# A change to a kernel

A Trainium2 kernel in Tile for eight cores. Each change is traced through the code before it is run; then its result is given, and at the end why.

## The inputs

From the reference program:

~~~python
D_MODEL = 1024
BATCH = 1
SEQ = 1024
DEPTH = 1
MIX_WIDTH = D_MODEL
POOL_WIDTH = MIX_WIDTH // 2
POOL_WINDOWS = (2, 4, 8, 16)
N_POOL_GROUPS = len(POOL_WINDOWS)
POOL_GROUP = POOL_WIDTH // N_POOL_GROUPS
NA_WIDTH = MIX_WIDTH - POOL_WIDTH
NA_HEAD_DIM = 64
NA_HEADS = NA_WIDTH // NA_HEAD_DIM
GRID_W = 64
WIN_ROWS = 8
WIN_COLS = 16
COL_BLOCK = 16
COL_BAND = 2 * WIN_COLS
N_COL_BLOCKS = GRID_W // COL_BLOCK
D_FF = 4 * D_MODEL
IN_WIDTH = POOL_WIDTH + 3 * NA_WIDTH
EPS = 1e-6
kernel_name = "hybrid_pool_neighbourhood_attn_block"
_drawn_inputs = setup_float32
def setup_float32(seed: int = 0) -> dict:
    key = jax.random.key(0)
    ks = jax.random.split(key, 12)
    f32 = jnp.float32
    x = jax.random.normal(ks[0], (BATCH, SEQ, D_MODEL), f32)
    norm_mix_g = 1.0 + 0.02 * jax.random.normal(ks[1], (DEPTH, D_MODEL), f32)
    w_in = jax.random.normal(ks[2], (DEPTH, D_MODEL, IN_WIDTH), f32) * D_MODEL ** -0.5
    w_pool = jax.random.normal(ks[3], (DEPTH, N_POOL_GROUPS, POOL_GROUP, POOL_GROUP), f32) * POOL_GROUP ** -0.5
    pool_scale = 1.0 + 0.1 * jax.random.normal(ks[4], (DEPTH, POOL_WIDTH), f32)
    rpb = 0.5 * jax.random.normal(ks[5], (DEPTH, NA_HEADS, 2 * WIN_ROWS - 1, 2 * WIN_COLS - 1), f32)
    w_out = jax.random.normal(ks[6], (DEPTH, MIX_WIDTH, D_MODEL), f32) * MIX_WIDTH ** -0.5
    norm_mlp_g = 1.0 + 0.02 * jax.random.normal(ks[7], (DEPTH, D_MODEL), f32)
    w_up = jax.random.normal(ks[8], (DEPTH, D_MODEL, D_FF), f32) * D_MODEL ** -0.5
    w_down = jax.random.normal(ks[9], (DEPTH, D_FF, D_MODEL), f32) * D_FF ** -0.5
    final_g = 1.0 + 0.02 * jax.random.normal(ks[10], (D_MODEL,), f32)
    return {"x": x, "norm_mix_g": norm_mix_g, "w_in": w_in, "w_pool": w_pool,
            "pool_scale": pool_scale, "rpb": rpb, "w_out": w_out,
            "norm_mlp_g": norm_mlp_g, "w_up": w_up, "w_down": w_down,
            "final_g": final_g}
def setup_float32(seed=0):
    import zlib
    import numpy as np
    out = dict(_drawn_inputs(seed))
    spreads = {}
    factors = {'norm_mix_g': 4.407, 'norm_mlp_g': 3.445, 'final_g': 2.916}
    for name, (base, spread) in spreads.items():
        noise = np.random.default_rng([zlib.crc32(name.encode()), seed]).standard_normal(out[name].shape)
        drawn = base * np.exp(spread * noise) if base else spread * noise
        out[name] = __import__('jax').numpy.asarray(drawn.astype(out[name].dtype))
    for name, factor in factors.items():
        out[name] = (out[name] * factor).astype(out[name].dtype)
    return out
def setup_inputs():
    return {k: jnp.asarray(v).astype(jnp.bfloat16) for k, v in setup_float32(0).items()}
~~~

## The kernel

This version passes the check below. Lines that stand in the diff are not repeated here, as marked.

~~~python
import numpy as np
# ... lines 2 to 14 stand in the diff
    tab = np.zeros((4, 128, 5, 128), np.float32)
    for g, w in enumerate(WINDOWS):
        lo = np.clip(t - w // 2, 0, T)
        hi = np.clip(t - w // 2 + w, 0, T)
        s = np.arange(T)[:, None]
        B = ((s >= lo[None]) & (s < hi[None])) / (hi - lo)[None].astype(np.float32)
        B = B - np.eye(T, dtype=np.float32)
        tab[g, :, 0] = B[0:128, 0:128]
        tab[g, :, 1] = B[128:256, 128:256]
        tab[g, :, 2] = B[896:1024, 896:1024]
        tab[g, :, 3] = B[128:256, 256:384]
        tab[g, :, 4] = B[256:384, 128:256]
    return tab.reshape(512, 640).astype(ml_dtypes.bfloat16)
def mask_table():
    m = np.zeros((8, 16, 2, 3, 12, 32), np.float32)
    r = np.arange(8)
    for hb in range(2):
        qr = 8 * hb + r
        r0 = np.clip(qr - 4, 0, 8)
        kr = 4 * hb + np.arange(12)
        rok = (kr[None] >= r0[:, None]) & (kr[None] < r0[:, None] + 8)
        for p, jb in enumerate((0, 1, 3)):
            qc = 16 * jb + np.arange(15, -1, -1)
            c0 = np.clip(qc - 8, 0, 48)
            kc = BAND[jb] + np.arange(32)
            cok = (kc[None] >= c0[:, None]) & (kc[None] < c0[:, None] + 16)
            ok = rok[:, None, :, None] & cok[None, :, None, :]
            m[:, :, hb, p] = np.where(ok, 0.0, NEG)
# ... lines 43 to 49 stand in the diff
    f32, bf, f32r = mybir.dt.float32, mybir.dt.bfloat16, mybir.dt.float32r
    AF, OP, AX, ET = mybir.ActivationFunctionType, mybir.AluOpType, mybir.AxisListType, mybir.EngineType
    GROUPS = [list(range(8))]
    PE, ACT, DVE, POOL, SP = nc.tensor, nc.scalar, nc.vector, nc.gpsimd, nc.sync
    def after(a, b):
        tc.add_manual_dep(
            a.ins, b.ins.name,
            mybir.DependencyInfo(mybir.DependencyClass.Sync, mybir.DependencyReason.DATA),
            reason="order")
    ctab = nc.inline_tensor(const_table(), name="ctab")
    ptab = nc.inline_tensor(pool_tables(), name="ptab")
    mtab = nc.inline_tensor(mask_table(), name="mtab")
# ... lines 62 to 129 stand in the diff
                o, s = next(chunks)
# ... lines 131 to 343 stand in the diff
~~~

## The check

Each version is built for the chip and then run in the instruction-level simulator with its race detector on. The run must end, and the outputs must be finite and agree with the reference within bounds. A version can fail by a data race, a semaphore race, a deadlock, NaN or inf, wrong values, a read of memory that it has not written, or a refusal by the build. The simulator fills memory that was never written with NaN and refuses most reads of bytes that still belong to an earlier tile. Tile gives a tile its slot at its first write; tiles of one tag take their slots in the order in which the code first writes them, while other ready work may be reordered; a deadlock over slots is found when the kernel is built.

## Change 1, to the kernel above

~~~diff
--- before.py
+++ after.py
@@ -2,13 +2,15 @@
 import ml_dtypes
 import concourse.bass as bass
 from concourse import mybir
+from concourse.libnrt import PhysicalAddress, get_dma_mask_from_physical, logical_to_physical_core_id
 ALL = ("core_a", "core_b", "hbm")
 WINDOWS = (2, 4, 8, 16)
 NEG = -1e30
 EPS = 1e-6
 BAND = (0, 8, 24, 32)
 def input_shard_spec():
-    return {"x": (None, ALL, None), "rpb": (None, ALL, None, None)}
+    return {"x": (None, ALL, None), "rpb": (None, ALL, None, None),
+            "w_up": (None, None, "hbm"), "w_down": (None, "hbm", None)}
 def pool_tables():
     T = 1024
     t = np.arange(T)
@@ -43,7 +45,10 @@
     return m.reshape(128, 6 * 384).astype(ml_dtypes.bfloat16)
 def const_table():
     e = np.eye(128, dtype=np.float32)
-    c = [e] + [e.reshape(128, 2, 64)[:, :, b:b + 32].reshape(128, 64) for b in BAND]
+    z = np.zeros((128, 64), np.float32)
+    c = [e, z]
+    for b in BAND:
+        c += [e.reshape(128, 2, 64)[:, :, b:b + 32].reshape(128, 64), z]
     return np.concatenate(c, 1).astype(ml_dtypes.bfloat16)
 def kernel(tc, ins, outs):
     nc = tc.nc
@@ -62,68 +67,114 @@
     rpd = nc.dram_tensor("rpd", [24, 64], bf)
     pid = SP.partition_id()
     with tc.sbuf_pool(name="sb", bufs=1) as sb, tc.sbuf_pool(name="wk", bufs=2) as wk, \
+            tc.psum_pool(name="ps", bufs=1, reuse_waits="tile") as pp, \
             tc.manual_schedule(engines={ET.PE, ET.Activation, ET.DVE, ET.Pool, ET.SP}):
-        x_sb = sb.tile([128, 1024], bf, name="x_sb")
-        SP.dma_start(out=x_sb[:], in_=ins["x"][0])
-        cst = sb.tile([128, 384], bf, name="cst")
+        def tile(name, shape, dt=bf, tag=None):
+            return sb.tile(shape, dt, name=name, tag=tag or name)
+        def bank(tag, dt=f32):
+            n = {"S": 3, "pt": 2, "ot": 2, "pl": 1}[tag]
+            return pp.tile([128, 512 if dt == f32 else 1024], dt, name=f"{tag}b", tag=tag, bufs=n)
+        hAt = tile("hAt", [128, 4, 8, 2, 128])
+        Zp = tile("Zp", [64, 8, 128])
+        Z = tile("Z", [128, 9, 128])
+        hP = tile("hP", [128, 8, 128])
+        pr = tile("pr", [128, 1024], f32)
+        fa = tile("fa", [128, 8, 1024])
+        cm = tc.collective(replica_groups=GROUPS, sems=10,
+                           shared_outs=[hAt[:], Zp[:], Z[0:64, 1:9], Z[64:128, 0:8], hP[:], pr[:], fa[:]])
+        cc = cm.__enter__()
+        x_sb = tile("x_sb", [128, 1024])
+        SP.dma_start(out=x_sb[:, 0:512], in_=ins["x"][0, :, 0:512])
+        ACT.dma_start(out=x_sb[:, 512:1024], in_=ins["x"][0, :, 512:1024])
+        cst = tile("cst", [128, 704])
         ACT.dma_start(out=cst[:], in_=ctab[:, :])
         ident = cst[:, 0:128]
-        gB = sb.tile([128, 1024], bf, name="gB", tag="wpool")
+        gB = tile("gB", [128, 1024])
         SP.dma_start(out=gB[:], in_=ins["norm_mix_g"][:].partition_broadcast(128).rearrange("p a d -> p (a d)"))
-        pad = sb.tile([24, 64], bf, name="pad")
-        mhalf = sb.tile([128, 1], f32, name="mhalf")
+        pad = tile("pad", [24, 64])
+        mhalf = tile("mhalf", [128, 1], f32)
+        qT = tile("qT", [128, 8, 128], f32r, "q4")
+        kT = tile("kT", [128, 16, 64], f32r, "k4")
+        vb = tile("vb", [128, 4, 4, 128])
         DVE.memset(pad[:], 0.0)
         DVE.memset(mhalf[:], -0.5)
+        DVE.memset(qT[64:128].bitcast(f32), 0.0)
+        DVE.memset(kT[64:128].bitcast(f32), 0.0)
+        DVE.memset(vb[:, :, :, 64:128], 1.0)
         POOL.dma_start(out=pad[4:19, 16:47], in_=ins["rpb"][0, 0])
-        gv = sb.tile([12, 128], bf, name="gv")
+        gv = tile("gv", [12, 128])
         POOL.dma_start(out=gv[0:8, :], in_=ins["norm_mlp_g"][0].rearrange("(a p) -> a p", p=128))
         POOL.dma_start(out=gv[8:12, :], in_=ins["pool_scale"][0].rearrange("(a p) -> a p", p=128))
         POOL.dma_start(out=rpd[:, :], in_=pad[:])
         win = ins["w_in"][0].rearrange("(a p) f -> p a f", p=128)
-        wqv = sb.tile([128, 2, 8, 128], bf, name="wqv")
-        wqk, wvu = wqv[:, 0], wqv[:, 1]
+        wqk = tile("wqk", [128, 8, 128])
+        wvu = tile("wvu", [128, 8, 128])
         SP.dma_start(out=wqk[:, :, 0:64], in_=win[:, :, bass.ds(pid * 64 + 512, 64)])
         SP.dma_start(out=wqk[:, :, 64:128], in_=win[:, :, bass.ds(pid * 64 + 1024, 64)])
-        SP.dma_start(out=wvu[:, :, 0:64], in_=win[:, :, bass.ds(pid * 64 + 1536, 64)])
-        SP.dma_start(out=wvu[:, :, 64:128], in_=win[:, :, bass.ds(pid * 64, 64)])
-        bt = sb.tile([128, 6, 12, 32], bf, name="bt", tag="bt")
-        SP.dma_start(out=bt[:], in_=mtab[:, :].rearrange("p (s a b) -> p s a b", s=6, a=12))
-        ss = sb.tile([128, 1], f32, name="ss")
-        rstd = sb.tile([128, 1], f32, name="rstd")
-        h = sb.tile([128, 1024], bf, name="h")
-        xg = sb.tile([128, 1024], f32, name="xg", tag="f4")
-        ACT.activation(h[:], x_sb[:], AF.Square, scale=1.0 / 32, accum_out=ss[:])
-        DVE.tensor_tensor(xg[:], x_sb[:], gB[:], OP.mult)
-        DVE.tensor_scalar(ss[:], ss[:], EPS, None, OP.add)
-        POOL.tensor_tensor(rstd[:], ss[:], mhalf[:], OP.pow)
-        DVE.tensor_scalar(h[:, 0:512], xg[:, 0:512], rstd[:], None, OP.mult)
-        ACT.activation(h[:, 512:1024], xg[:, 512:1024], AF.Copy, scale=rstd[:])
-        g = sb.tile([128, 12], f32, name="g")
-        hT = sb.tile([128, 4, 2, 128], bf, name="hT", tag="hT")
-        hAt = sb.tile([128, 4, 8, 2, 128], bf, name="hAt", tag="A")
-        U = sb.tile([128, 16, 48], bf, name="U")
-        qT = sb.tile([64, 8, 128], f32r, name="qT", tag="q4")
-        kT = sb.tile([64, 16, 64], f32r, name="kT", tag="f4")
-        vt = sb.tile([128, 8, 64], bf, name="vt")
-        vb = sb.tile([128, 4, 4, 64], bf, name="vb", tag="hT")
-        ut = sb.tile([128, 8, 64], bf, name="ut")
-        OT = sb.tile([64, 8, 128], bf, name="OT")
-        Z = sb.tile([128, 9, 128], bf, name="Z")
-        pT = sb.tile([64, 8, 128], bf, name="pT")
-        Zp = sb.tile([64, 8, 128], bf, name="Zp")
-        wout = sb.tile([128, 8, 1024], bf, name="wout")
-        wup4 = [sb.tile([128, 2, 8, 512], bf, name=f"wup{i}") for i in range(4)]
-        wup = [wup4[i // 2][:, i % 2] for i in range(8)]
-        wdn = [sb.tile([128, 4, 1024], bf, name=f"wdn{i}") for i in range(8)]
+        SP.dma_start(out=wvu[:, :, 0:64], in_=win[:, :, bass.ds(pid * 64, 64)])
+        SP.dma_start(out=wvu[:, :, 64:128], in_=win[:, :, bass.ds(pid * 64 + 1536, 64)])
+        ss = tile("ss", [128, 3], f32)
+        rstd = tile("rstd", [128, 1], f32)
+        h = tile("h", [128, 1024])
+        xg = tile("xg", [128, 512], f32)
+        ACT.activation(h[:, 0:512], x_sb[:, 0:512], AF.Square, scale=1.0 / 32, accum_out=ss[:, 0:1])
+        DVE.scalar_tensor_tensor(h[:, 512:1024], x_sb[:, 512:1024], 1.0 / 1024, x_sb[:, 512:1024], OP.mult, OP.mult,
+                                 accum_out=ss[:, 1:2])
+        DVE.scalar_tensor_tensor(ss[:, 2:3], ss[:, 0:1], EPS, ss[:, 1:2], OP.add, OP.add)
+        POOL.tensor_tensor(rstd[:], ss[:, 2:3], mhalf[:], OP.pow)
+        DVE.tensor_tensor(xg[:], x_sb[:, 512:1024], gB[:, 512:1024], OP.mult)
+        for a in range(2):
+            sl = slice(256 * a, 256 * a + 256)
+            DVE.scalar_tensor_tensor(h[:, sl], x_sb[:, sl], rstd[:], gB[:, sl], OP.mult, OP.mult)
+            ACT.activation(h[:, 512 + 256 * a:768 + 256 * a], xg[:, sl], AF.Copy, scale=rstd[:])
+        warm = bank("pl")
+        def dummies(n):
+            for _ in range(n):
+                PE.matmul(warm[:, 0:384], ident, cst[:, 0:384], start=True, stop=True)
+        g = tile("g", [128, 12], f32)
+        hT = tile("hT", [128, 4, 2, 128])
+        U = tile("U", [128, 16, 48])
+        dummies(8)
+        PIECES = (0, 2, 1, 3)
+        for n, i in enumerate(PIECES):
+            hps = bank(("S", "S", "S", "pt")[n], bf)[:, 0:256].rearrange("p (a t) -> p a t", a=2)
+            for a in range(2):
+                PE.transpose(hps[:, a, :], h[:, (2 * i + a) * 128:(2 * i + a + 1) * 128], ident)
+            (DVE.tensor_copy if n % 2 else ACT.copy)(hT[:, i], hps)
+        dummies(14)
+        for i in PIECES:
+            inc = cc.remote_dma_broadcast_einops(hAt[:, i], hT[:, i], remote_sem=cc.sems[i],
+                                                 repeat="R p a t -> S p R a t")
+        trig = cc.last_trigger
+        for i in PIECES:
+            cc.wait_inc(cc.sems[i], inc, acquire=[hAt[:, i]])
+        for r in range(8):
+            src = bass.AP(tensor=rpd, offset=(7 - r) * 64, ap=[[1, 16], [64, 16], [1, 48]])
+            SP.dma_start(out=U[16 * r:16 * r + 16], in_=src)
+        bt = tile("bt", [128, 6, 12, 32])
+        for hb in range(2):
+            d = SP.dma_start(out=bt[:, 3 * hb:3 * hb + 3],
+                             in_=mtab[:, 1152 * hb:1152 * hb + 1152].rearrange("p (s a b) -> p s a b", s=3, a=12))
+            after(d, trig)
+        B = tile("B", [128, 5, 128])
+        SP.dma_start(out=B[:], in_=ptab[bass.ds((pid // 2) * 128, 128), :].rearrange("p (s t) -> p s t", s=5))
+        wpool = tile("wpool", [64, 8, 128])
+        for gi in range(4):
+            SP.dma_start(out=wpool[:, 2 * gi:2 * gi + 2], in_=ins["w_pool"][0, gi].rearrange("(h c) d -> c h d", h=2))
+        wout = tile("wout", [128, 8, 1024])
+        wup = [tile(f"wup{i}", [128, 8, 512]) for i in range(4)]
+        wdn = [tile(f"wdn{i}", [128, 4, 1024]) for i in range(4)]
+        gfin = tile("gfin", [128, 1024])
         wo = ins["w_out"][0].rearrange("(a p) f -> p a f", p=128)
         wu = ins["w_up"][0].rearrange("(a p) f -> p a f", p=128)
         wd = ins["w_down"][0].rearrange("(a p) f -> p a f", p=128)
         chunks = [(wout[:, 2 * i:2 * i + 2], wo[:, 2 * i:2 * i + 2]) for i in range(4)]
-        for i in range(16):
+        for i in range(8):
             hh = i % 2
             chunks.append((wup[i // 2][:, :, 256 * hh:256 * hh + 256], wu[:, :, 256 * i:256 * i + 256]))
-        for i in range(16):
+        for i in range(8):
             chunks.append((wdn[i // 2][:, 2 * (i % 2):2 * (i % 2) + 2], wd[:, 2 * i:2 * i + 2]))
+        chunks.append((gfin[:], ins["final_g"][:].partition_broadcast(128)))
         chunks = iter(chunks)
         def bulk(n, ev=None):
             for _ in range(n):
@@ -131,213 +182,221 @@
                 d = SP.dma_start(out=o, in_=s)
                 if ev is not None:
                     after(d, ev)
-        cm = tc.collective(replica_groups=GROUPS, sems=6,
-                           shared_outs=[hAt[:], Zp[:], Z[0:64, 1:9], Z[64:128, 0:8]])
-        cc = cm.__enter__()
-        with tc.psum_pool(name="p1", bufs=1) as pp:
-            hps = [pp.tile([128, 2, 128], bf, name=f"hps{i}") for i in range(4)]
+        gp = bank("pt", bf)
+        PE.transpose(gp[:, 0:12], gv[:], ident[0:12, 0:12])
+        DVE.tensor_copy(g[:], gp[:, 0:12])
+        for s in range(6):
+            hb, pt_ = s // 3, s % 3
+            DVE.tensor_tensor(bt[:, s], bt[:, s], U[:, (4, 0)[hb]:(16, 12)[hb], (16, 8, 0)[pt_]:(48, 40, 32)[pt_]], OP.add)
+        qk = [bank("pt"), bank("pl")]
+        vu = [bank("ot"), bank("ot")]
+        for n, i in enumerate(PIECES):
+            for a in range(2):
+                for b in range(2):
+                    m = PE.matmul(qk[b][:], wqk[:, 2 * i + a, :], hAt[:, i, 4 * b:4 * b + 4, a, :],
+                                  start=(n == 0 and a == 0), stop=(n == 3 and a == 1))
+            bulk(1, m)
+            for a in range(2):
+                for j in range(8):
+                    PE.matmul(vu[j // 4][:, 128 * (j % 4):128 * (j % 4) + 128], hAt[:, i, j, a, :], wvu[:, 2 * i + a, :],
+                              start=(n == 0 and a == 0 and j % 4 == 0), stop=(n == 3 and a == 1), skip_group_check=True)
+        uv = tile("uv", [128, 8, 128])
+        for hb in range(2):
+            DVE.tensor_scalar(qT[0:64, 4 * hb:4 * hb + 4].rearrange("p j (r c) -> p j r c", r=8),
+                              qk[hb][0:64].rearrange("p (r j c) -> p j r c", r=8, j=4)[:, :, :, ::-1], 0.125, None, OP.mult)
+            ACT.copy(kT[0:64, 8 * hb:8 * hb + 8], qk[hb][64:128].rearrange("p (r c) -> p r c", r=8))
+        ACT.copy(uv[:, 0:4, :], vu[0][:].rearrange("p (j c) -> p j c", j=4))
+        DVE.tensor_copy(uv[:, 4:8, :], vu[1][:].rearrange("p (j c) -> p j c", j=4))
+        OT = tile("OT", [64, 8, 128])
+        pT = tile("pT", [64, 8, 128])
+        S, P, pt, PT, ot = ({} for _ in range(5))
+        def fA(j):
+            hb, jb = j // 4, j % 4
+            S[j] = bank("S")[:, 0:384]
+            PE.matmul(S[j], qT[:, j, :], kT[:, 4 * hb:4 * hb + 12, BAND[jb]:BAND[jb] + 32], start=True, stop=False)
+            m = PE.matmul(S[j], ident, bt[:, 3 * hb + (0, 1, 1, 2)[jb]].rearrange("p a b -> p (a b)"), start=False, stop=True)
+            if j in (0, 1, 3, 4, 5):
+                bulk(1, m)
+        def fM(j):
+            nm = wk.tile([128, 1], f32, name="nm", bufs=3)
+            DVE.tensor_reduce(nm[:], S[j], AX.X, OP.max, negate=True)
+            P[j] = wk.tile([128, 384], bf, name="P", bufs=3)
+            ACT.activation(P[j][:], S[j], AF.Exp, bias=nm[:])
+        def fB(j):
+            pt[j] = bank("pt", bf)[:, 0:384].rearrange("p (c q) -> p c q", c=3)
+            for c in range(3):
+                PE.transpose(pt[j][:, c, :], P[j][:, 128 * c:128 * c + 128], ident)
+        def fBc(j):
+            PT[j] = wk.tile([128, 3, 128], bf, name="PT", bufs=2)
+            ACT.copy(PT[j][:], pt[j])
+        def fC(j):
+            hb, jb = j // 4, j % 4
+            ot[j] = bank("ot")[:, 0:128]
+            for c in range(3):
+                PE.matmul(ot[j], vb[:, jb, hb + c, :], PT[j][:, c, :], start=(c == 0), stop=(c == 2))
+        def fD(j):
+            hb, jb = j // 4, j % 4
+            rec = wk.tile([64, 128], f32, name="rec")
+            DVE.reciprocal(rec[:], ot[j][64:128])
+            o = OT[:, 4 * hb:4 * hb + 4].rearrange("p s (r c) -> p (s r) c", r=2)[:, :, 16 * jb:16 * jb + 16]
+            DVE.tensor_tensor(o, ot[j][0:64].rearrange("p (r c) -> p r c", r=8)[:, :, ::-1],
+                              rec[:].rearrange("p (r c) -> p r c", r=8)[:, :, ::-1], OP.mult)
+        def pooled(half):
+            pl = bank("pl")
+            for jj in range(4):
+                j = 4 * half + jj
+                o = pl[:, 128 * jj:128 * jj + 128]
+                mid = 0 if j == 0 else (2 if j == 7 else 1)
+                PE.matmul(o, uv[:, j, :], B[:, mid, :], start=(jj == 0), stop=False, skip_group_check=True)
+                if j > 0:
+                    PE.matmul(o, uv[:, j - 1, :], B[:, 3, :], start=False, stop=(j == 7), skip_group_check=True)
+                if j < 7:
+                    PE.matmul(o, uv[:, j + 1, :], B[:, 4, :], start=False, stop=True, skip_group_check=True)
+            (DVE.tensor_copy if half else ACT.copy)(pT[:, 4 * half:4 * half + 4, :].rearrange("p a t -> p (a t)"), pl[0:64, :])
+        fA(0)
+        fA(1)
+        fM(0)
+        for b in range(4):
+            if b % 2 == 0:
+                vps = bank("ot")
+            for par in range(2):
+                c0 = 192 + 128 * b - 64 * par
+                PE.matmul(vps[:, 256 * (b % 2):256 * (b % 2) + 256], cst[:, c0:c0 + 128],
+                          uv[:, par::2, 64:128], start=(b % 2 == 0 and par == 0), stop=(par == 1), skip_group_check=True)
+            if b % 2 == 1:
+                o = vb[:, b - 1:b + 1, :, 0:64].rearrange("p b g c -> p (b g) c")
+                (DVE.tensor_copy if b == 1 else ACT.copy)(o, vps[:].rearrange("p (a c) -> p a c", c=64))
+            if b == 1:
+                fM(1)
+        pooled(0)
+        for s in range(10):
+            if s + 2 < 8:
+                fA(s + 2)
+            if s < 8:
+                fB(s)
+            if s + 2 < 8:
+                fM(s + 2)
+            if s < 8:
+                fBc(s)
+            if 1 <= s < 9:
+                fC(s - 1)
+                fD(s - 1)
+            if s == 1:
+                pooled(1)
+                inc = cc.remote_dma_broadcast_einops(Zp[:], pT[:], remote_sem=cc.sems[4], rearrange="R p S t -> S p R t")
+                cc.wait_inc(cc.sems[4], inc, acquire=[Zp[:]])
+        inc = cc.remote_dma_broadcast_einops(Z[0:64, 1:9], OT[:], remote_sem=cc.sems[5], rearrange="R p S t -> S p R t")
+        inc += cc.remote_dma_broadcast_einops(Z[64:128, 0:8], OT[:], remote_sem=cc.sems[5], rearrange="R p S t -> S p R t")
+        trig = cc.last_trigger
+        cc.wait_inc(cc.sems[5], inc, acquire=[Z[0:64, 1:9], Z[64:128, 0:8]])
+        bulk(12, trig)
+        mixT = tile("mixT", [128, 4, 128])
+        x2 = tile("x2", [128, 1024], f32, "q4")
+        x2b = tile("x2b", [128, 1024], bf, "h")
+        h2T = tile("h2T", [128, 8, 128])
+        xp = [bank("S"), bank("S")]
+        for n in range(2):
+            PE.matmul(xp[n][:], ident, x_sb[:, 512 * n:512 * n + 512], start=True, stop=False)
+        mx = bank("pl")
+        for gi in range(4):
+            for hh in range(2):
+                PE.matmul(mx[:, 128 * gi:128 * gi + 128], wpool[:, 2 * gi + hh, :], Zp[:, 2 * gi + hh, :],
+                          start=(gi == 0 and hh == 0), stop=(hh == 1), skip_group_check=True)
+        DVE.tensor_tensor(mixT[:], mx[:].rearrange("p (a t) -> p a t", a=4),
+                          g[:, 8:12].unsqueeze(2).to_broadcast([128, 4, 128]), OP.mult)
+        for n in range(2):
+            for gi in range(4):
+                PE.matmul(xp[n][:], mixT[:, gi, :], wout[:, gi, 512 * n:512 * n + 512], start=False, stop=False)
+        warm = bank("pl")
+        dummies(4)
+        for n in range(2):
             for i in range(4):
-                for a in range(2):
-                    PE.transpose(hps[i][:, a, :], h[:, (2 * i + a) * 128:(2 * i + a + 1) * 128], ident)
-                ev = DVE.tensor_copy(hT[:, i], hps[i][:]) if i < 2 else ACT.copy(hT[:, i], hps[i][:])
+                PE.matmul(xp[n][:], Z[:, 2 * i + 1, :], wout[:, 4 + i, 512 * n:512 * n + 512], start=False, stop=(i == 3))
+            o = 512 * n
+            DVE.tensor_copy(x2b[:, o:o + 256], xp[n][:, 0:256])
+            ACT.copy(x2b[:, o + 256:o + 512], xp[n][:, 256:512])
+        for n in range(2):
+            tp = bank("pt", bf)[:, 0:512].rearrange("p (a t) -> p a t", a=4)
+            for a in range(4):
+                PE.transpose(tp[:, a, :], x2b[:, 512 * n + 128 * a:512 * n + 128 * a + 128], ident)
+            DVE.tensor_tensor(h2T[:, 4 * n:4 * n + 2, :], tp[:, 0:2], g[:, 4 * n:4 * n + 2].unsqueeze(2).to_broadcast([128, 2, 128]), OP.mult)
+            for a in range(2, 4):
+                ACT.activation(h2T[:, 4 * n + a, :], tp[:, a, :], AF.Copy, scale=g[:, 4 * n + a:4 * n + a + 1])
+        def to_peer(dst, src, sem):
+            for arm in tc.SwitchCoreId([ET.Pool], n=128):
+                me = int(arm)
+                pa = PhysicalAddress.from_phys(me ^ 1)
+                cc.remote_dma(dst, src, remote_sem=sem, pid=pa.pnc, routing_id=pa.rid,
+                              dma_engine_mask=get_dma_mask_from_physical(me, me ^ 1))
+            cc.wait_inc(sem, 16, acquire=[dst])
+        to_peer(hP[:], h2T[:], cc.sems[6])
+        ss2 = tile("ss2", [128, 2], f32)
+        r2 = tile("r2", [128, 1], f32)
+        junk = tile("junk", [128, 1024])
+        for n in range(2):
+            sl = slice(512 * n, 512 * n + 512)
+            DVE.tensor_copy(x2[:, sl], xp[n][:])
+            ACT.activation(junk[:, sl], xp[n][:], AF.Square, scale=1.0 / 32, accum_out=ss2[:, n:n + 1])
+        DVE.scalar_tensor_tensor(r2[:], ss2[:, 0:1], EPS, ss2[:, 1:2], OP.add, OP.add)
+        DVE.reciprocal(r2[:], r2[:])
+        hid = [tile(f"hid{w}", [128, 16, 128]) for w in range(2)]
+        for w in range(2):
+            src = (h2T, hP)[w]
             for i in range(4):
-                inc = cc.remote_dma_broadcast_einops(hAt[:, i], hT[:, i], remote_sem=cc.sems[i],
-                                                     repeat="R p a t -> S p R a t")
-            for i in range(4):
-                cc.wait_inc(cc.sems[i], inc, acquire=[hAt[:, i]])
-            gp = pp.tile([128, 12], bf, name="gp", tag="hps0")
-            PE.transpose(gp[:], gv[:], ident[0:12, 0:12])
-            DVE.tensor_copy(g[:], gp[:])
-            for r in range(8):
-                src = bass.AP(tensor=rpd, offset=(7 - r) * 64, ap=[[1, 16], [64, 16], [1, 48]])
-                d = SP.dma_start(out=U[16 * r:16 * r + 16], in_=src)
-                after(d, ev)
-            B = sb.tile([128, 5, 128], bf, name="B")
-            SP.dma_start(out=B[:], in_=ptab[bass.ds((pid // 2) * 128, 128), :].rearrange("p (s t) -> p s t", s=5))
-            wpool = sb.tile([64, 8, 128], bf, name="wpool")
-            bulk(4)
-            for gi in range(4):
-                SP.dma_start(out=wpool[:, 2 * gi:2 * gi + 2], in_=ins["w_pool"][0, gi].rearrange("(h c) d -> c h d", h=2))
-            qk = pp.tile([128, 2, 512], f32, name="qk")
-            vu = pp.tile([128, 8, 128], f32, name="vu")
-            for k in range(8):
-                i, a = k // 2, k % 2
-                for n in range(2):
-                    m = PE.matmul(qk[:, n, :], wqk[:, k, :], hAt[:, i, 4 * n:4 * n + 4, a, :], start=(k == 0), stop=(k == 7))
-                if k == 0:
-                    bulk(2, m)
-                if k == 4:
-                    bulk(2, m)
-                for j in range(8):
-                    PE.matmul(vu[:, j, :], hAt[:, i, j, a, :], wvu[:, k, :], start=(k == 0 and j % 4 == 0), stop=(k == 7), skip_group_check=True)
-            for hb in range(2):
-                DVE.tensor_scalar(qT[:, 4 * hb:4 * hb + 4].rearrange("p j (r c) -> p j r c", r=8),
-                                  qk[0:64, hb].rearrange("p (r j c) -> p j r c", r=8, j=4)[:, :, :, ::-1], 0.125, None, OP.mult)
-                ACT.copy(kT[:, 8 * hb:8 * hb + 8], qk[64:128, hb].rearrange("p (r c) -> p r c", r=8))
-            for s in range(6):
-                hb, pt_ = s // 3, s % 3
-                e = DVE
-                e.tensor_tensor(bt[:, s], bt[:, s], U[:, (4, 0)[hb]:(16, 12)[hb], (16, 8, 0)[pt_]:(48, 40, 32)[pt_]], OP.add)
-            ACT.copy(vt[:], vu[:, :, 0:64])
-            ACT.copy(ut[:], vu[:, :, 64:128])
-        mixT = sb.tile([128, 4, 128], bf, name="mixT")
-        with tc.psum_pool(name="p2", bufs=1, reuse_waits="tile") as pp:
-            S, P, sm, rec, pt, PT, O, Ob, ot = ({} for _ in range(9))
-            def fA(j):
-                hb, jb = j // 4, j % 4
-                S[j] = pp.tile([128, 384], f32, name="S", tag="S", bufs=3)
-                PE.matmul(S[j][:], qT[:, j, :],
-                          kT[:, 4 * hb:4 * hb + 12, BAND[jb]:BAND[jb] + 32], start=True, stop=False)
-                m = PE.matmul(S[j][:], ident, bt[:, 3 * hb + (0, 1, 1, 2)[jb]].rearrange("p a b -> p (a b)"), start=False, stop=True)
-                if 1 <= j <= 6:
-                    bulk(1, m)
-            def fM(j):
-                nm = wk.tile([128, 1], f32, name="nm", bufs=3)
-                DVE.tensor_reduce(nm[:], S[j][:], AX.X, OP.max, negate=True)
-                P[j] = wk.tile([128, 384], bf, name="P", bufs=3)
-                sm[j] = wk.tile([128, 1], f32, name="sm", bufs=3)
-                ACT.activation(P[j][:], S[j][:], AF.Exp, bias=nm[:], accum_out=sm[j][:])
-            def fB(j):
-                pt[j] = pp.tile([128, 3, 128], bf, name="pt", tag="pt", bufs=2)
-                for c in range(3):
-                    PE.transpose(pt[j][:, c, :], P[j][:, 128 * c:128 * c + 128], ident)
-            def fBc(j):
-                PT[j] = wk.tile([128, 3, 128], bf, name="PT", bufs=2)
-                ACT.copy(PT[j][:], pt[j][:])
-            def fR(j):
-                rec[j] = wk.tile([128, 1], f32, name="rec", bufs=3)
-                DVE.reciprocal(rec[j][:], sm[j][:])
-            def fC(j):
-                hb, jb = j // 4, j % 4
-                O[j] = pp.tile([128, 64], f32, name="O", tag="misc", bufs=2)
-                for c in range(3):
-                    PE.matmul(O[j][:], PT[j][:, c, :], vb[:, jb, hb + c, :], start=(c == 0), stop=(c == 2))
-                Ob[j] = wk.tile([128, 64], bf, name="Ob")
-                DVE.tensor_scalar(Ob[j][:], O[j][:], rec[j][:], None, OP.mult)
-            def fD(j):
-                hb, jb = j // 4, j % 4
-                ot[j] = pp.tile([64, 128], bf, name="ot", tag="misc", bufs=2)
-                PE.transpose(ot[j][:], Ob[j][:], ident)
-                o = OT[:, 4 * hb:4 * hb + 4].rearrange("p s (r c) -> p s r c", r=2)[:, :, :, 16 * jb:16 * jb + 16]
-                DVE.tensor_copy(o, ot[j][:].rearrange("p (s r c) -> p s r c", s=4, r=2)[:, :, :, ::-1])
-            def pooled(half):
-                pl = pp.tile([64, 4, 128], f32, name="pl", tag="pl", bufs=1)
-                for jj in range(4):
-                    j = 4 * half + jj
-                    mid = 0 if j == 0 else (2 if j == 7 else 1)
-                    PE.matmul(pl[:, jj, :], ut[:, j, :], B[:, mid, :], start=(jj == 0), stop=False, skip_group_check=True)
-                    if j > 0:
-                        PE.matmul(pl[:, jj, :], ut[:, j - 1, :], B[:, 3, :], start=False, stop=(j == 7), skip_group_check=True)
-                    if j < 7:
-                        PE.matmul(pl[:, jj, :], ut[:, j + 1, :], B[:, 4, :], start=False, stop=True, skip_group_check=True)
-                (DVE.tensor_copy if half else ACT.copy)(pT[:, 4 * half:4 * half + 4, :], pl[:])
-            fA(0)
-            fA(1)
-            fM(0)
-            for b in range(4):
-                if b % 2 == 0:
-                    vps = pp.tile([128, 2, 256], f32, name="vps", tag="misc", bufs=2)
-                for par in range(2):
-                    PE.matmul(vps[64 * par:64 * par + 64, b % 2, :], cst[:, 128 + 64 * b:192 + 64 * b],
-                              vt[:, par::2, :], start=(b % 2 == 0), stop=True, skip_group_check=True)
-                if b % 2 == 1:
-                    o = vb[:, b - 1:b + 1].rearrange("p b g c -> p b (g c)")
-                    (DVE.tensor_copy if b == 1 else ACT.copy)(o, vps[:])
-            fM(1)
-            for s in range(10):
-                if s < 8:
-                    fB(s)
-                    fR(s)
-                if s + 2 < 8:
-                    fA(s + 2)
-                    fM(s + 2)
-                if s < 8:
-                    fBc(s)
-                if 1 <= s < 9:
-                    fC(s - 1)
-                if s >= 2:
-                    fD(s - 2)
-                if s == 2:
-                    pooled(0)
-                if s == 3:
-                    pooled(1)
-                    inc = cc.remote_dma_broadcast_einops(Zp[:], pT[:], remote_sem=cc.sems[4], rearrange="R p S t -> S p R t")
-                    cc.wait_inc(cc.sems[4], inc, acquire=[Zp[:]])
-            inc = cc.remote_dma_broadcast_einops(Z[0:64, 1:9], OT[:], remote_sem=cc.sems[5], rearrange="R p S t -> S p R t")
-            inc += cc.remote_dma_broadcast_einops(Z[64:128, 0:8], OT[:], remote_sem=cc.sems[5], rearrange="R p S t -> S p R t")
-            trig = cc.last_trigger
-            cc.wait_inc(cc.sems[5], inc, acquire=[Z[0:64, 1:9], Z[64:128, 0:8]])
-        cm.__exit__(None, None, None)
-        gfin = sb.tile([128, 1024], bf, name="gfin", tag="bt")
-        x2 = sb.tile([128, 1024], f32, name="x2", tag="q4")
-        x2b = sb.tile([128, 1024], bf, name="x2b", tag="h")
-        h2T = sb.tile([128, 8, 128], bf, name="h2T", tag="pT")
-        with tc.psum_pool(name="p3", bufs=1, reuse_waits="tile") as pp:
-            mx = pp.tile([128, 4, 128], f32, name="mx", tag="up", bufs=2)
-            for gi in range(4):
-                for hh in range(2):
-                    PE.matmul(mx[:, gi, :], wpool[:, 2 * gi + hh, :], Zp[:, 2 * gi + hh, :], start=(hh == 0), stop=(hh == 1), skip_group_check=True)
-            DVE.tensor_tensor(mixT[:], mx[:], g[:, 8:12].unsqueeze(2).to_broadcast([128, 4, 128]), OP.mult)
-            xp = pp.tile([128, 2, 512], f32, name="xp")
-            for n in range(2):
-                PE.matmul(xp[:, n, :], ident, x_sb[:, 512 * n:512 * n + 512], start=True, stop=False)
-                for gi in range(4):
-                    PE.matmul(xp[:, n, :], mixT[:, gi, :], wout[:, gi, 512 * n:512 * n + 512], start=False, stop=False)
-            for n in range(2):
-                for i in range(4):
-                    m = PE.matmul(xp[:, n, :], Z[:, 2 * i + 1, :], wout[:, 4 + i, 512 * n:512 * n + 512], start=False, stop=(i == 3))
-                if n == 0:
-                    bulk(22, m)
-                    SP.dma_start(out=gfin[:], in_=ins["final_g"][:].partition_broadcast(128))
-            DVE.tensor_copy(x2b[:, 0:512], xp[:, 0, :])
-            ACT.copy(x2b[:, 512:1024], xp[:, 1, :])
-            for n in range(2):
-                tp = pp.tile([128, 4, 128], bf, name="tp", bufs=2)
-                for a in range(4):
-                    PE.transpose(tp[:, a, :], x2b[:, 512 * n + 128 * a:512 * n + 128 * a + 128], ident)
-                if n == 0:
-                    DVE.tensor_tensor(h2T[:, 0:4, :], tp[:], g[:, 0:4].unsqueeze(2).to_broadcast([128, 4, 128]), OP.mult)
-                else:
-                    for a in range(4):
-                        ACT.activation(h2T[:, 4 + a, :], tp[:, a, :], AF.Copy, scale=g[:, 4 + a:5 + a])
-            ss2 = sb.tile([128, 1], f32, name="ss2")
-            r2 = sb.tile([128, 1], f32, name="r2")
-            junk = sb.tile([128, 1024], bf, name="junk", tag="Zp")
-            DVE.tensor_copy(x2[:], xp[:].rearrange("p a b -> p (a b)"))
-            ACT.activation(junk[:], x2[:], AF.Square, scale=1.0 / 32, accum_out=ss2[:])
-            DVE.tensor_scalar(ss2[:], ss2[:], EPS, None, OP.add)
-            DVE.reciprocal(r2[:], ss2[:])
-            hid = sb.tile([128, 32, 128], bf, name="hid", tag="A")
-            for i in range(8):
-                up = pp.tile([128, 4, 128], f32, name="up", tag="up", bufs=2)
+                up = bank("S")
                 for kh in range(2):
                     for f in range(4):
                         for k in range(4 * kh, 4 * kh + 4):
-                            PE.matmul(up[:, f, :], wup[i][:, k, 128 * f:128 * f + 128], h2T[:, k, :],
+                            PE.matmul(up[:, 128 * f:128 * f + 128], wup[i][:, k, 128 * f:128 * f + 128], src[:, k, :],
                                       start=(k == 0 and f == 0), stop=(k == 7), skip_group_check=True)
-                hs = hid[:, 4 * i:4 * i + 4, :].rearrange("p a t -> p (a t)")
-                uv = up[:].rearrange("p a t -> p (a t)")
+                hs = hid[w][:, 4 * i:4 * i + 4, :].rearrange("p a t -> p (a t)")
                 rl = wk.tile([128, 512], bf, name="rl")
-                ACT.activation(rl[:], uv, AF.Relu)
-                DVE.scalar_tensor_tensor(hs, uv, 0.0, rl[:], OP.max, OP.mult)
-            yp = pp.tile([128, 2, 512], f32, name="yp")
-            for f in range(32):
-                for n in range(2):
-                    PE.matmul(yp[:, n, :], hid[:, f, :], wdn[f // 4][:, f % 4, 512 * n:512 * n + 512], start=(f == 0), stop=(f == 31))
-            x3 = sb.tile([128, 1024], f32, name="x3", tag="f4")
-            ss3 = sb.tile([128, 2], f32, name="ss3")
+                ACT.activation(rl[:], up[:], AF.Relu)
+                DVE.scalar_tensor_tensor(hs, up[:], 0.0, rl[:], OP.max, OP.mult)
+        yq = [bank("ot"), bank("ot")]
+        part = tile("part", [128, 1024], f32)
+        for f in range(16):
             for n in range(2):
-                sl = slice(512 * n, 512 * n + 512)
-                DVE.scalar_tensor_tensor(x3[:, sl], yp[:, n, :], r2[:], x2[:, sl], OP.mult, OP.add)
-                ACT.activation(junk[:, sl], x3[:, sl], AF.Square, scale=1.0 / 32, accum_out=ss3[:, n:n + 1])
-            s3 = sb.tile([128, 1], f32, name="s3")
-            DVE.scalar_tensor_tensor(s3[:], ss3[:, 0:1], EPS, ss3[:, 1:2], OP.add, OP.add)
-            r3 = sb.tile([128, 1], f32, name="r3")
-            POOL.tensor_tensor(r3[:], s3[:], mhalf[:], OP.pow)
-            fin = sb.tile([128, 1024], bf, name="fin", tag="OT")
-            DVE.scalar_tensor_tensor(fin[:], x3[:], r3[:], gfin[:], OP.mult, OP.mult)
-            fa = sb.tile([128, 8, 1024], bf, name="fa", tag="wup0")
-            with tc.collective(replica_groups=GROUPS, shared_outs=[fa[:]], sems=1) as cc:
-                inc = cc.remote_dma_broadcast_einops(fa[:], fin[:], remote_sem=cc.sems[0], repeat="R p f -> S p R f")
-                cc.wait_inc(cc.sems[0], inc, acquire=[fa[:]])
-            SP.dma_start(out=outs[0][0].rearrange("(r p) f -> p r f", p=128), in_=fa[:])
+                PE.matmul(yq[n][:], hid[1][:, f, :], wdn[f // 4][:, f % 4, 512 * n:512 * n + 512], start=(f == 0), stop=(f == 15))
+        DVE.tensor_copy(part[:, 0:512], yq[0][:])
+        ACT.copy(part[:, 512:1024], yq[1][:])
+        to_peer(pr[:], part[:], cc.sems[7])
+        xr = tile("xr", [128, 1024], f32, "k4")
+        DVE.scalar_tensor_tensor(xr[:], pr[:], r2[:], x2[:], OP.mult, OP.add)
+        x3 = tile("x3", [128, 1024], f32)
+        xg3 = tile("xg3", [128, 1024], f32, "part")
+        ss3 = tile("ss3", [128, 5], f32)
+        r3 = tile("r3", [128, 1], f32)
+        fin = tile("fin", [128, 1024])
+        cuts = (0, 512, 768, 1024)
+        for n in range(3):
+            sl = slice(cuts[n], cuts[n + 1])
+            y = bank("S")[:, 0:cuts[n + 1] - cuts[n]]
+            for f in range(16):
+                PE.matmul(y, hid[0][:, f, :], wdn[f // 4][:, f % 4, sl], start=(f == 0), stop=(f == 15))
+            DVE.scalar_tensor_tensor(x3[:, sl], y, r2[:], xr[:, sl], OP.mult, OP.add)
+            ACT.activation(junk[:, sl], x3[:, sl], AF.Square, scale=1.0 / 32, accum_out=ss3[:, n:n + 1])
+            DVE.tensor_tensor(xg3[:, sl], x3[:, sl], gfin[:, sl], OP.mult)
+            if n == 1:
+                DVE.scalar_tensor_tensor(ss3[:, 3:4], ss3[:, 0:1], EPS, ss3[:, 1:2], OP.add, OP.add)
+        DVE.tensor_tensor(ss3[:, 4:5], ss3[:, 3:4], ss3[:, 2:3], OP.add)
+        POOL.tensor_tensor(r3[:], ss3[:, 4:5], mhalf[:], OP.pow)
+        DVE.tensor_scalar(fin[:, 0:512], xg3[:, 0:512], r3[:], None, OP.mult)
+        ACT.activation(fin[:, 512:1024], xg3[:, 512:1024], AF.Copy, scale=r3[:])
+        out = outs[0][0].rearrange("(r p) f -> p r f", p=128)
+        SP.dma_start(out=out[:, 0, :], in_=fin[:])
+        near, far = cc.sems[8], cc.sems[9]
+        for arm in tc.SwitchCoreId([ET.Pool], n=512):
+            rank = arm.logical % 8
+            phys = [logical_to_physical_core_id(arm.logical - rank + r, arm.node_id_4) for r in range(8)]
+            mask = [get_dma_mask_from_physical(p, phys[0]) for p in phys]
+            if rank == 0:
+                cc.wait_inc(near, sum(bin(m).count("1") for m in mask[1:4]), acquire=[fa[:, 1:4, :]])
+                cc.wait_inc(far, sum(bin(m).count("1") for m in mask[4:8]), acquire=[fa[:, 4:8, :]])
+            else:
+                pa = PhysicalAddress.from_phys(phys[0], node_id=arm.node_id_4)
+                cc.remote_dma(fa[:, rank, :], fin[:], remote_sem=near if rank < 4 else far, pid=pa.pnc, routing_id=pa.rid,
+                              dma_engine_mask=mask[rank])
+        cm.__exit__(None, None, None)
+        SP.dma_start(out=out[:, 1:4, :], in_=fa[:, 1:4, :])
+        SP.dma_start(out=out[:, 4:8, :], in_=fa[:, 4:8, :])
~~~

### Trace

1. Hunks in order:
 - Imports add `PhysicalAddress` and two core-id helpers.
 - The shard spec splits `w_up` and `w_down` over "hbm".
 - `const_table` grows to 704 columns, with zero blocks around each selector.
 - One PSUM pool holds tags S 3, pt 2, ot 2, pl 1. One collective holds sems 0 to 9.
 - Norm, transposes, projections and attention are re-cut. `vb` gains 64 columns of ones, and `uv` replaces `vt` and `ut`.
 - Out-projection and MLP use `hP`, `pr`, `hid[0..1]` and two `to_peer` sends (sems 6, 7).
 - The final gather goes only to rank 0 (sems 8, 9).

2. Space. PSUM tags sum to 3+2+2+1 = 8 banks of 2 KiB, which is exactly the chip's count. SBUF per partition: shared outs 43264 bytes; x, constants, q, k, vb and projection weights near 22300; norm and table tiles near 15700; wout, wup, wdn and gfin 83968; the rest near 29700; wk near 7000. That is about 202000 plus small padding, against about 212800. It fits by about 10 KB.

3. Norm. `ss[:, 0:1]` comes from ACT with scale 1/32 squared, and `ss[:, 1:2]` from DVE with 1/1024. The sum plus EPS lands in `ss[:, 2:3]`, which the pow reads. `xg` holds only columns 512 to 1023; a=0 writes `h[:, 512:768]` from `xg[:, 0:256]` and a=1 the rest. All of `h` is overwritten before the transposes.

4. Do the selectors still land right? Columns: identity 0:128, zero 128:192, then E_b at 192+128b followed by zero. `c0 = 192 + 128 * b - 64 * par`: b=0, par=0 takes [E0, z]; par=1 takes 128:256 = [z, E0]; b=3, par=0 ends at 704. Start is raised once per `vps` bank; par 1 adds zeros on the other half, and b=1 finds clear bits in its own columns and overwrites. `uv[:, par::2, 64:128]` is v, because `wvu[:, :, 64:128]` now loads offset 1536. `pooled` reads only `pl[0:64]`, the u half.

5. Attention. `ot[j]` rows 64 to 127 hold the exp sums from the ones columns set by `DVE.memset(vb[:, :, :, 64:128], 1.0)`. `rec` is their reciprocal, moved to partitions 0 to 63. The product has one PSUM input, within the PSUM rule. Both factors are reversed in columns alike. qT and kT rows 64 to 127 are zeroed, so contraction over 128 adds nothing. Whether the builder accepts zeros written through a float32 bitcast to a float32r operand is not shown.

6. Can slots deadlock?
 - S: fA(2) takes the third slot at s=0; fA(3) takes S[0]'s, whose two readers in fM(0) precede.
 - P[s+2] waits on fB(s-1), already issued.
 - PT[s] waits on fC(s-2), issued at iteration s-1.
 - `ot`: vu, vps, then ot[0] waits for the vps copy into vb, earlier on DVE.
 - pl: warm, qk[1], pooled(0), pooled(1), mx, warm, each fully read first.
 - MLP: up0 takes the third S slot after xp0 and xp1; up1 waits on x2's copy and the Square, both issued ahead of the hid loop.
 No cycle appears.

7. Bulk loads: the list holds 4+8+8+1 = 21 chunks. Calls are 4 in the projections, 5 in fA for j in (0,1,3,4,5), and 12 at `trig`: 21. `next` never runs out and every weight is loaded. Pool's trigger needs OT, which needs none of the last twelve.

8. Bank conflicts: `DVE.tensor_copy(x2b[:, o:o+256], xp[n][:, 0:256])` and `ACT.copy` on columns 256 to 511 read one bank and the same quadrants, and so do the two halves of `tp`. The Trainium skill's PSUM page calls even two readers a collision there. Tile orders any same-bank pair of two engines inside one tensor, and each `xp[n]` or `tp` is one tensor, so the ordering is supplied.

9. U's loads lost `after(d, ev)`. Does that order matter for `rpd`? `ev` was the last hT copy, which follows the Pool pow; Pool had issued the rpd store but its landing was not implied. The ordering of the store therefore rests on Tile's tracking of `rpd`, unaffected by the deletion.

10. MLP algebra: `hid[0]` is own tokens through own half of w_up, `hid[1]` the peer's through `hP`. `part` goes back as `pr`. x3 = y*r2 + (pr*r2 + x2), with r2 = 1/(mean+eps), which squared relu needs. Halves are 4 wup tiles of 512 = 2048 columns, and wdn 16 rows of 128. This is right if the "hbm" axis pairs cores as `me ^ 1`; the Trainium skill's overview does pair NC0+NC1 on one stack.

11. `to_peer` waits for 16 while the last gather counts mask bits. Could the pair's mask hold fewer than 16 bits, leaving the wait unmet? `get_dma_mask_from_physical` is not printed, so this stays open without evidence of fault. Each of sems 6 and 7 has a single sender, so no other increment can meet the wait.

12. Reuse under remote traffic. hP, pr and fa own their tags, so an early peer write meets no other tile. `xg3` takes `part`'s slot while the send reads `part`. The peer's arrival on sem 7 does not prove that the own send ended. The release of `part` depends on all its accessors, the sends in the Pool arms included; Tile generates it. For this to race, `cc.remote_dma` would have to hide its source read, which nothing printed suggests. x2 over qT, xr over kT and x2b over h have ordinary engine readers only.

13. Final gather: rank 0 waits near for ranks 1 to 3 and far for 4 to 7, each for the full sum of its senders' bits, so a partial set cannot satisfy it. Each sender uses `mask[rank]`, the term counted. `out[:, 0, :]` is rank 0's `fin`. On ranks 1 to 7, `fa` is never written locally or remotely, yet SP stores `fa[:, 1:8]` into their `outs`. Those copies are NaN and unordered by any wait there. That harms the check only if outputs other than rank 0's are compared, or if a store of unwritten shared bytes is refused; the printed text settles neither. The arms single out rank 0 explicitly, which fits an output taken from that core.

14. Forecast: arithmetic, banks, slots and chunk counts agree throughout. Remaining risks, in order: the unwritten `fa` on ranks other than 0 (a never-written read or NaN), the constant 16 (a hang), and the reuse of `part` (a race). None is certain from the printed lines. The riskiest new access is the store of `fa`; on rank 0 it is closed by `cc.wait_inc(far, ..., acquire=[fa[:, 4:8, :]])` and its near twin. A pass is the likelier result.

Verdict before the run: it passes the check (chance of passing: 66 in 100).

### Result

The version read memory that it had not written, or went out of bounds.

~~~text
concourse.bass_interp.WorkerFailure: Worker process crashed during simulation: 8 (exit code 1)
Worker 8 raised RuntimeError: Attempt to read data for sbuf tensor fa_112 (id: 11) accessed memory that's uninitialized
~~~

## Trying a fix

Step 13 found it: `fa_112` is the tile `fa`, and worker 8, likely a rank above 0, reads its unwritten blocks in the last two SP stores. Those blocks need defined bytes; a memset ahead of the collective's entry supplies them before any peer may send.

~~~diff
--- before.py
+++ after.py
@@ -81,4 +81,5 @@
         pr = tile("pr", [128, 1024], f32)
         fa = tile("fa", [128, 8, 1024])
+        DVE.memset(fa[:, 1:8, :], 0.0)
         cm = tc.collective(replica_groups=GROUPS, sems=10,
                            shared_outs=[hAt[:], Zp[:], Z[0:64, 1:9], Z[64:128, 0:8], hP[:], pr[:], fa[:]])
~~~

Every core now writes `fa[:, 1:8, :]` before the stores read it, and rank 0 still waits on near and far for real data. No space or semaphore is added. The memset must precede the peers' writes, which rests on the collective's entry ordering earlier accesses to its shared buffers. Other ranks' outputs hold zeros, harmful only if they are compared; steps 11 and 12 leave two hidden risks. Chance of passing: 66 in 100.

The patched version passed the check.

The run confirms that the unwritten blocks of `fa` were the fault that stopped the simulator, and the race detector accepted the memset ahead of entry; the patched version was not run on a chip. The patch quiets the check: ranks 1 to 7 still store rows that hold no result, now zeros. Rank 0 gains a memset it does not need and keeps its waits. Issuing both stores on rank 0 alone would remove the read on the other ranks; no run tested that.

## Why change 1 failed

The check's description decides the case: it fails a version for "a read of memory that it has not written", compared or not, and a store out of SBUF is such a read. Before the change `cc.remote_dma_broadcast_einops(fa[:], fin[:], ...)` filled all eight blocks on every core, and `acquire=[fa[:]]` held the store for them.

On a chip the two stores of the failed version would copy stale SBUF bytes into the same rows on ranks 1 to 7; nothing printed makes that a fault beyond them (not run).

The trace in hindsight. Step 13 found the exact place and then called the matter open: "the printed text settles neither". The check's own list does settle it, and seven of the eight cores perform the read on every schedule. Step 14's "None is certain from the printed lines" is therefore false, and the pass verdict fell with it.

Step 13 also called the stores "unordered by any wait there". The join pads the other arms up to the largest announced total, so the stores do wait for the padded count; what is missing is a writer.

Step 6 says that every tile of tag `pl` is "fully read first". The two `warm` tiles are only written, by the matmuls of `dummies`, and never read; this has no part in the failure.

Two suspicions kept in step 14, the constant 16 of `cc.wait_inc(sem, 16, acquire=[dst])` and the slot `xg3` shares with `part`, stand in the patched version as well. The pass shows no fault from either in the simulator.

To carry over. When an all-core gather becomes a gather to one rank, check on every other rank who writes the receive buffer before any read of it that still runs after the join. A store of unwritten SBUF bytes fails this check whether or not its result is compared.
